# A change to a kernel

A Trainium2 kernel in Tile. Each change is traced through the code before it is run; then its result is given, and at the end why.

## The inputs

From the reference program:

~~~python
D_MODEL = 1024
BATCH = 1
SEQ = 256
DEPTH = 2
N_EVEN = (DEPTH + 1) // 2
N_ODD = DEPTH // 2
D_PLE = 256
EPS = 1e-6
CONV_GROUPS = 8
CONV_GROUP_DIM = 64
CONV_DIM = CONV_GROUPS * CONV_GROUP_DIM
CONV_WIDTH = 3
GMLP_HEADS = 8
GMLP_HEAD_DIM = 64
GMLP_DIM = GMLP_HEADS * GMLP_HEAD_DIM
GMLP_CHUNK = 128
EVEN_IN = 3 * CONV_DIM + 2 * GMLP_DIM
EVEN_MIX = CONV_DIM + GMLP_DIM
MLA_HEADS = 8
MLA_NOPE = 64
MLA_ROPE = 32
MLA_V = 64
MLA_QK = MLA_NOPE + MLA_ROPE
Q_LORA = 384
KV_LORA = 256
ROPE_THETA = 10000.0
ATTN_BLOCK = 128
MLSTM_HEADS = 4
MLSTM_QK = 64
MLSTM_V = 128
MLSTM_CHUNK = 64
ODD_IN = Q_LORA + KV_LORA + MLA_ROPE + 2 * MLSTM_HEADS * MLSTM_QK + 2 * MLSTM_HEADS * MLSTM_V + 2 * MLSTM_HEADS
ODD_MIX = MLA_HEADS * MLA_V + MLSTM_HEADS * MLSTM_V
D_FF = -(-8 * D_MODEL // (3 * 256)) * 256
DEPTH_2 = 1
N_MIXERS = 4
CONV_WIDTH_2 = 31
HGRN_EXPAND = 128
HGRN_HEADS = D_MODEL // HGRN_EXPAND
HGRN_CHUNK = 64
POOL_WINDOWS = (2, 4, 8, 16)
SB_HEADS = 16
def setup_inputs(seed=0):
    out = dict(first_inputs(seed))
    for name, value in second_inputs(seed + 1).items():
        if name != "x":
            out[name + "_2"] = value
    return out
def setup_inputs(seed=0):
    import zlib
    import numpy as np
    out = dict(_drawn_inputs(seed))
    spreads = {}
    factors = {'g_ple': 4.353,
     'ev_g_v': 3.758,
     'od_g_qa': 8.0,
     'od_g_kva': 8.0,
     'od_g_q': 8.0,
     'od_g_k': 8.0,
     'od_g_mh': 4.839,
     'ada_b_2': 5.266,
     'norm_mix_g_2': 8.0,
     'norm_ffn_g_2': 5.127,
     'conv_b_in_2': 8.0,
     'conv_b_dw_2': 8.0,
     'conv_ln_g_2': 8.0,
     'conv_ln_b_2': 8.0,
     'moe_b_rg_2': 8.0,
     'moe_b_re_2': 22.256}
    for name, (base, spread) in spreads.items():
        noise = np.random.default_rng([zlib.crc32(name.encode()), seed]).standard_normal(out[name].shape)
        drawn = base * np.exp(spread * noise) if base else spread * noise
        out[name] = __import__('jax').numpy.asarray(drawn.astype(out[name].dtype))
    for name, factor in factors.items():
        out[name] = (out[name] * factor).astype(out[name].dtype)
    return out
~~~

## The kernel

This version passes the check below. Parts that the changes do not touch are left out, as marked.

~~~python
import math
from contextlib import ExitStack
import concourse.bass as bass
import concourse.tile as tile
from concourse import mybir
from concourse._compat import with_exitstack
F32 = mybir.dt.float32
F32R = mybir.dt.float32r
BF16 = mybir.dt.bfloat16
I32 = mybir.dt.int32
AF = mybir.ActivationFunctionType
ALU = mybir.AluOpType
# ... lines 13 to 23 left out
def kernel_body(ctx, tc, A, out, stop=None):
# ... lines 25 to 30 left out
    ring = ctx.enter_context(tc.tile_pool(name="ring", bufs=4))
    split = ctx.enter_context(tc.tile_pool(name="split", bufs=8, side="right"))
    dram = ctx.enter_context(tc.tile_pool(name="scratch", bufs=1, space=DRAM))
    ps_stack = ExitStack()
    ps = ps_stack.enter_context(tc.tile_pool(name="ps", bufs=1, space=PSUM))
    def psum(tag):
        return ps.tile([128, 512], F32, name=tag, tag=tag, bufs={"mm": 4, "tp": 2, "aux": 2}[tag])
    def act(o, i, f, scale=1.0, bias=0.0, accum_out=None):
        if accum_out is None:
            return S.activation(o, i, f, bias=bias, scale=scale)
        return S.activation(o, i, f, bias=bias, scale=scale, accum_out=accum_out)
    def tt(o, a, b, op, e=None):
        return (e or V).tensor_tensor(o, a, b, op=op)
    def ts(o, a, s1, s2, op0, op1=None, e=None):
        if op1 is None:
            return (e or V).tensor_scalar(o, a, s1, None, op0=op0)
        return (e or V).tensor_scalar(o, a, s1, s2, op0=op0, op1=op1)
    def stt(o, a, s, b, op0, op1, accum_out=None):
        if accum_out is None:
            return V.scalar_tensor_tensor(o, a, s, b, op0=op0, op1=op1)
        return V.scalar_tensor_tensor(o, a, s, b, op0=op0, op1=op1, accum_out=accum_out)
    def red(o, i, op):
        return V.tensor_reduce(o, i, op=op, axis=AX.X)
    MUL, ADD, SUB, MAX, MIN = ALU.mult, ALU.add, ALU.subtract, ALU.max, ALU.min
    BG_EVERY = 12
    count = [0]
    last_due = [0]
    fills = []
    pumping = [False]
    def pump(force=False):
        if pumping[0]:
            return
        pumping[0] = True
        while fills and (force or fills[0][0] <= count[0]):
            fills.pop(0)[1]()
        pumping[0] = False
    def fill(gap, fn):
        due = max(count[0], last_due[0]) + gap
        last_due[0] = due
        fills.append((due, fn))
    def flush():
        pump(force=True)
        last_due[0] = count[0]
    def mm(o, lhsT, rhs, start, stop_):
        T.matmul(o, lhsT, rhs, start=start, stop=stop_)
        if not pumping[0]:
            count[0] += 1
            if background and count[0] >= quiet[0] and count[0] % BG_EVERY == 0:
                background.pop(0)()
            pump()
    def mm3(o, x, w, start, stop_):
        mm(o, x[0], w[0], start, False)
        mm(o, x[0], w[1], False, False)
        mm(o, x[1], w[0], False, stop_)
    seq = [(nk, sum(p_[4] for p_ in parts)) for nk, parts in weight_plan()]
    ADA_FROM = 20
    halves = []
    first_half = []
    for i, (nk, n) in enumerate(seq):
# ... lines 90 to 96 stand in the diff
    background = []
    ada_raw = {}
    ada_steps = []
    def prep(between=None):
        j = at_[0]
        at_[0] += 1
        i, k0, nk = halves[j]
        n = seq[i][1]
        if k0 == 0:
            raws[0] = ring.tile([128, 2048], F32, name="raw", tag="raw")
            pieces = 2 if between else 1
            f = seq[i][0] * n
            for q in range(pieces):
                c = slice(q * f // pieces, (q + 1) * f // pieces)
                SP.dma_start(raws[0][:, c], A["dense"][i, :, c])
            if i >= ADA_FROM and (i - ADA_FROM) * 2 % 7 < 2 and ada_steps:
                ada_load(*ada_steps.pop(0))
        hl = split.tile([128, 2, 1024], F32R, name="hl", tag="hl")
        hi, lo = hl[:, 0, :], hl[:, 1, :]
        f = nk * n
        src = raws[0][:, k0 * n:k0 * n + f]
        act(hi[:, :f], src, AF.Copy)
        tt(lo[:, :f], src, hi[:, :f].bitcast(F32), SUB)
        for k in range(nk):
            ready[i, k0 + k] = j, hi[:, k * n:(k + 1) * n], lo[:, k * n:(k + 1) * n]
    def need(i, k):
# ... lines 123 to 135 stand in the diff
    xTl = xp.tile([128, 2, 8, 128], F32R, name="xTl", tag="xTl")
    ident = const.tile([128, 128], F32, name="ident")
    G.memset(ident, 1.0)
    G.affine_select(out=ident, in_=ident, pattern=[[1, 128]], compare_op=ALU.is_equal, fill=0.0,
                    base=0, channel_multiplier=-1)
    mhalf = const.tile([128, 32], F32, name="mhalf")
    G.memset(mhalf, -0.5)
    upper = const.tile([128, 128], F32, name="upper")
    G.memset(upper, 1.0)
    G.affine_select(out=upper, in_=upper, pattern=[[1, 128]], compare_op=ALU.is_ge, fill=0.0,
                    base=0, channel_multiplier=-1)
    supper = const.tile([128, 128], F32, name="supper")
    G.memset(supper, 1.0)
    G.affine_select(out=supper, in_=supper, pattern=[[1, 128]], compare_op=ALU.is_gt, fill=0.0,
                    base=0, channel_multiplier=-1)
    cmask = const.tile([128, 256], F32, name="cmask")
    G.memset(cmask, 0.0)
    G.affine_select(out=cmask[:, 128:], in_=cmask[:, 128:], pattern=[[-1, 128]], compare_op=ALU.is_ge,
                    fill=NEG, base=0, channel_multiplier=1)
    ones = const.tile([128, 128], F32, name="ones")
    G.memset(ones, 1.0)
    col, ncol = col_plan()
    vc = const.tile([128, ncol], F32, name="vc")
    S.dma_start(vc, A["cols"])
    pos_i = const.tile([128, 2], I32, name="pos_i")
    S.dma_start(pos_i, A["pos"])
    rowp, nrow = row_plan()
    rows = const.tile([128, nrow], F32, name="rows")
    G.dma_start(rows, row_bcast(A["rows"], nrow))
    def row(name):
        o, n = rowp[name]
        return rows[:, o:o + n]
    ws_stack = ExitStack()
    l0 = ws_stack.enter_context(tc.tile_pool(name="l0", bufs=1))
    wsT = l0.tile([128, 8, 128], F32, name="wsT")
    yTh = l0.tile([128, 2, 8, 128], F32R, name="yTh")
    yTl = l0.tile([128, 2, 8, 128], F32R, name="yTl")
    def t512(name, pool, bufs=2):
        return pool.tile([128, 512], F32, name=name, tag=name, bufs=bufs)
    x0T = {}
    for h in range(2):
        for g in range(2):
            x0T[h, g] = t512("cs" if h == 0 else "bs", l0).rearrange("p (k t) -> p k t", k=4)
    G.dma_start(wsT, A["wsT"])
    gv_row = l0.tile([128, 512], F32, name="gv_row")
    G.dma_start(gv_row, row_bcast(A["g_v"], 512))
    ada_row = dram.tile([1, 6 * D], F32, name="ada_row")
    rstd = [None, None]
    junk = const.tile([128, D], BF16, name="junk")
    def power(o, i, n):
        G.tensor_tensor(o, i, mhalf[:, :n], op=ALU.pow)
    def norm_stat(h, want_half=False):
        ss = small.tile([128, 1], F32, name="ss", tag=f"ss{h}")
        act(junk, X[:, h, :], AF.Square, accum_out=ss)
        ms = small.tile([128, 1], F32, name="ms", tag=f"ms{h}")
        ts(ms, ss, 1.0 / D, EPS, MUL, ADD)
        rs = small.tile([128, 2], F32, name="rs", tag=f"rs{h}")
        power(rs[:, 0:1], ms, 1)
        if want_half:
            tt(rs[:, 1:2], rs[:, 0:1], mhalf[:, 0:1], MUL, e=G)
        rstd[h] = rs
    def affine(dst, src, g, sc, bi=None):
        for i in range(4):
            k = 4 * g + i
            act(dst[:, i, :], src[:, i, :], AF.Identity, scale=sc[:, k:k + 1],
                bias=0.0 if bi is None else bi[:, k:k + 1])
    def x_split(h, g, gcol, src, bi=None):
        xf = small.tile([128, 4, 128], F32, name="xf", tag="xf")
        affine(xf, src, g, vc[:, gcol:gcol + 8] if isinstance(gcol, int) else gcol, bi)
        sl = slice(4 * g, 4 * g + 4)
        V.tensor_copy(xTh[:, h, sl, :], xf)
        tt(xTl[:, h, sl, :], xf, xTh[:, h, sl, :].bitcast(F32), SUB)
    def x_transpose(h, g, gcol):
        tp = psum("tp").rearrange("p (k t) -> p k t", k=4)
        for i in range(4):
            k = 4 * g + i
            T.transpose(tp[:, i, :], X[:, h, k * 128:(k + 1) * 128], ident)
        x_split(h, g, gcol, tp)
    def diag_rstd(h):
        dg = small.tile([128, 128], F32, name="dg", tag=f"dg{h}", bufs=1)
        ts(dg, ident, rstd[h][:, 0:1], None, MUL, e=G)
        return dg
    def x_scaled_t(tp, h, g, dg):
        for i in range(4):
            k = 4 * g + i
            T.matmul(tp[:, i, :], X[:, h, k * 128:(k + 1) * 128], dg, start=True, stop=True)
    QUIET = 30
    def boundary(h, gcol, want_half=False, gap=8):
        quiet[0] = count[0] + QUIET
        last_due[0] = count[0]
        fill(gap, lambda: x_transpose(h, 0, gcol))
        fill(3, lambda: x_transpose(h, 1, gcol))
        fill(2, lambda: norm_stat(h, want_half))
    def xw(h, k):
        return xTh[:, h, k, :], xTl[:, h, k, :]
    def half_chunk(pt, n, h, blocks, x_of=xw, k0s=(0, 4), nks=(4, 4), first=True, last=True):
        for bi, w in enumerate(blocks):
            for kk in range(nks[bi]):
                hi, lo = w(kk)
                mm3(pt[:, :n], x_of(h, k0s[bi] + kk), (hi[:, :n], lo[:, :n]),
                    first and bi == 0 and kk == 0,
# ... lines 237 to 246 stand in the diff
        for bi in range(2):
            b = nxt()
            for h in range(2):
                half_chunk(pts[h], n, h, [b], k0s=(4 * bi,), first=bi == 0, last=bi == 1)
                if bi == 1:
                    evac(h, pts[h][:, :n])
    def split_t(dst_hi, dst_lo, tp):
        act(dst_hi, tp, AF.Copy)
        tt(dst_lo, tp, dst_hi.bitcast(F32), SUB)
    def resid(h, n, pt):
        sl = X[:, h, n * 512:(n + 1) * 512]
        tt(sl, sl, pt, ADD)
    def x0_split(h, g):
        SP.dma_start(x0T[h, g], A["xT"][:, h, 4 * g:4 * g + 4, :])
        gcol = col["g_mix"] + 4 * g
        xf = small.tile([128, 4, 128], F32, name="xf", tag="xf")
        for i in range(4):
            ts(xf[:, i, :], x0T[h, g][:, i, :], vc[:, gcol + i:gcol + i + 1], None, MUL)
        sl = slice(4 * g, 4 * g + 4)
        V.tensor_copy(xTh[:, h, sl, :], xf)
        tt(xTl[:, h, sl, :], xf, xTh[:, h, sl, :].bitcast(F32), SUB)
    x0_split(0, 0)
    prep(True)
    x0_split(1, 0)
    prep()
    x0_split(0, 1)
    x0_split(1, 1)
    prep()
    prep()
    for h in range(2):
        SP.dma_start(X[:, h, :], A["x"][0, h * 128:(h + 1) * 128, :])
    for h in range(2):
        norm_stat(h)
    cact = const.tile([128, 8], F32, name="cact")
    def rope_tables():
        lp = small
        posf = lp.tile([128, 2], F32, name="posf", bufs=1)
        V.tensor_copy(posf, pos_i)
        invf = lp.tile([128, 16], F32, name="invf", bufs=1)
        for j in range(16):
            V.memset(invf[:, j:j + 1], float(bass_f32(10000.0 ** (-2.0 * j / 32))))
        ang = lp.tile([128, 2, 16], F32, name="ang", bufs=1)
        for h in range(2):
            ts(ang[:, h, :], invf, posf[:, h:h + 1], None, MUL)
        for q, shift in enumerate((0.25, 0.0)):
            kk = lp.tile([128, 2, 16], F32, name="kk", bufs=1, tag=f"kk{q}")
            ts(kk, ang, 1.0 / (2 * math.pi), shift, MUL, ADD)
            ts(kk, kk, 12582912.0, -12582912.0, ADD, ADD)
            rr = lp.tile([128, 2, 16], F32, name="rr", bufs=1, tag=f"rr{q}")
            stt(rr, kk, -6.28125, ang, MUL, ADD)
            c2 = float(bass_f32(2 * math.pi - 6.28125, 12))
            stt(rr, kk, -c2, rr, MUL, ADD)
            stt(rr, kk, -(2 * math.pi - 6.28125 - c2), rr, MUL, ADD)
            if q == 0:
                ts(rr, rr, math.pi / 2, None, ADD)
            ts(rr, rr, 3.1415925, -3.1415925, MIN, MAX)
            act(kk, rr, AF.Sin)
            for h in range(2):
                for w_, gn in enumerate((row("gq_pe"), row("gk_pe"))):
                    V_dst = rope[:, h, w_, q]
                    if q == 0:
                        tt(V_dst, gn.rearrange("p (a f) -> p a f", a=2),
                           kk[:, h:h + 1, :].to_broadcast([128, 2, 16]), MUL)
                    else:
                        stt(V_dst[:, 0:1, :], gn[:, 16:32].rearrange("p (a f) -> p a f", a=1), -1.0,
                            kk[:, h:h + 1, :], MUL, MUL)
                        tt(V_dst[:, 1:2, :], gn[:, 0:16].rearrange("p (a f) -> p a f", a=1),
                           kk[:, h:h + 1, :], MUL)
    rope = const.tile([128, 2, 2, 2, 2, 16], F32, name="rope")
    gqk = const.tile([96, 1], F32, name="gqk")
    tt(gqk, vc[0:96, col["g_q"]:col["g_q"] + 1], vc[0:96, col["g_k"]:col["g_k"] + 1], MUL)
    tt(wsT, wsT, upper[:, None, :].to_broadcast([128, 8, 128]), MUL)
    ada_acc = {}
    def ada_load(j, half):
        raw = ring.tile([128, 2048], F32, name="raw", tag="raw")
        rv = raw.rearrange("p (k n) -> p k n", n=512)
        SP.dma_start(raw, A["ada"][2 * j + half])
        for kk in range(4):
            background.append(lambda kk=kk: ada_mac(j, 4 * half + kk, rv[:, kk, :]))
    def ada_mac(j, k, w_):
        if k == 0:
            ada_acc[j] = small.tile([128, 512], F32, name="ada_acc", tag="ada_acc", bufs=1)
            ts(ada_acc[j], w_, cact[:, 0:1], None, MUL)
        else:
            stt(ada_acc[j], w_, cact[:, k:k + 1], ada_acc[j], MUL, ADD)
        if k == 7:
            br = small.tile([1, 512], F32, name="ada_b", tag="ada_b", bufs=1)
            G.dma_start(br, A["ada_b"][0:1, 512 * j:512 * (j + 1)])
            background.insert(0, lambda: None)
            background.insert(1, lambda: ada_sum(j, br))
    def ada_sum(j, br):
        pt = psum("aux")
        T.matmul(pt[0:1, :], ones[:, 0:1], ada_acc[j], start=True, stop=True)
        tt(br, pt[0:1, :], br, ADD)
        if j // 2 in (2, 5):
            G.dma_start(ada_row[0:1, 512 * j:512 * (j + 1)], br)
        else:
            background.insert(0, lambda: ada_columns(j, br))
    def ada_columns(j, br):
        pt = psum("aux")
        for i in range(4):
            T.matmul(pt[:, i:i + 1], br[0:1, i * 128:(i + 1) * 128], ones[0:1, 0:1], start=True, stop=True)
        V.tensor_copy(modc[:, 4 * j:4 * j + 4], pt[:, 0:4])
    modc = const.tile([128, 48], F32, name="modc")
    for j in range(12):
        for half in range(2):
            ada_steps.append((j, half))
    mx = l0
    vn = [None, None]
    gu = [None, None]
    cs = [None, None]
    zc = [None, None]
    bs = [None, None]
    zcT = mx.tile([128, 4, 258], F32, name="zcT")
    V.memset(zcT[:, :, 0:2], 0.0)
    cv = mx.tile([128, 4, 256], F32, name="cv")
    def ev_v(h, pt):
        v_ = t512("gv", mx)
        act(v_, pt, AF.Gelu_apprx_tanh, scale=rstd[h][:, 0:1])
        sq = t512("sq", mx, 1)
        tt(sq, v_, v_, MUL)
        st = small.tile([128, 8], F32, name="st8", tag=f"st8{h}")
        red(st, sq.rearrange("p (a d) -> p a d", a=8), ADD)
        ts(st, st, 1.0 / 64, EPS, MUL, ADD)
        r8 = small.tile([128, 8], F32, name="r8", tag=f"r8{h}")
        power(r8, st, 8)
        tt(v_.rearrange("p (a d) -> p a d", a=8), v_.rearrange("p (a d) -> p a d", a=8),
           r8[:, :, None].to_broadcast([128, 8, 64]), MUL)
        vn[h] = v_
# ... lines 376 to 393 left out
        t_ = psum("tp").rearrange("p (k t) -> p k t", k=4)
        for i in range(4):
            T.transpose(t_[:, i, :], src[:, i * 128:(i + 1) * 128], ident)
        split_t(yTh[:, h, k0:k0 + 4, :], yTl[:, h, k0:k0 + 4, :], t_)
    def ev_c(h, pt):
        cs[h] = t512("cs", mx)
        act(cs[h], pt, AF.Identity, scale=rstd[h][:, 0:1])
    def ev_x(h, pt):
        zc[h] = cs[h]
        stt(zc[h], pt, rstd[h][:, 0:1], cs[h], MUL, MUL)
        def tr():
            t_ = psum("tp").rearrange("p (k t) -> p k t", k=4)
            for i in range(4):
                T.transpose(t_[:, i, :], zc[h][:, i * 128:(i + 1) * 128], ident)
            act(zcT[:, :, 2 + 128 * h:130 + 128 * h], t_, AF.Copy)
            if h == 1:
                c0 = col["ev_w_conv"]
                for k in range(4):
                    ts(cv[:, k, :], zcT[:, k, 0:256], vc[:, c0 + k:c0 + k + 1], None, MUL)
                    for j in (1, 2):
                        stt(cv[:, k, :], zcT[:, k, j:j + 256], vc[:, c0 + 4 * j + k:c0 + 4 * j + k + 1],
                            cv[:, k, :], MUL, ADD)
        fill(8, tr)
    def ev_b(h, pt):
        bs[h] = t512("bs", mx)
        act(bs[h], pt, AF.Identity, scale=rstd[h][:, 0:1])
        def tr():
            t_ = psum("tp").rearrange("p (k t) -> p k t", k=4)
            for i in range(4):
                T.transpose(t_[:, i, :], bs[h][:, i * 128:(i + 1) * 128], ident)
            ya = cv[:, :, 128 * h:128 * h + 128]
            tt(ya, t_, ya, MUL)
            act(yTh[:, h, 0:4, :], ya, AF.Copy)
            tt(yTl[:, h, 0:4, :], ya, yTh[:, h, 0:4, :].bitcast(F32), SUB)
        fill(6, tr)
    dense(512, ev_v)
    dense(512, ev_u)
    for h in range(2):
        fill(12, lambda h=h: spatial(h))
    for h in range(2):
        fill(12, lambda h=h: y_transpose(h, yb[h], 4))
    dense(512, ev_c)
    dense(512, ev_x)
    dense(512, ev_b)
    def yw(h, k):
        return yTh[:, h, k, :], yTl[:, h, k, :]
    def out_proj(korder, gcol, yw, want_half=False):
        pts = {}
        for n in range(2):
            b = nxt()
# ... lines 444 to 456 stand in the diff
        ap_ = fs.enter_context(tc.tile_pool(name=f"ffn{l}", bufs=1, reuse_waits="tile"))
        aTh = ap_.tile([128, 2, 22, 128], F32R, name="aTh")
        aTl = ap_.tile([128, 2, 22, 128], F32R, name="aTl", tag="aTl")
        at = {}
        def a_transpose(h, src, k0, nk):
            t_ = psum("tp").rearrange("p (k t) -> p k t", k=4)
            for i in range(nk):
                T.transpose(t_[:, i, :], src[:, i * 128:(i + 1) * 128], ident)
            split_t(aTh[:, h, k0:k0 + nk, :], aTl[:, h, k0:k0 + nk, :], t_[:, :nk, :])
        def ev_gate(h, pt):
            n = pt.shape[1]
            at[h] = t512("at", ap_, 3)
            act(at[h][:, :n], pt, AF.Silu, scale=rstd[h][:, 0:1])
        def ev_up(j, h, pt):
            n = pt.shape[1]
            a_ = at[h]
            stt(a_[:, :n], pt, rstd[h][:, 0:1], a_[:, :n], MUL, MUL)
            fill(8, lambda: a_transpose(h, a_, 4 * j, n // 128))
        for j in range(FULL):
            if l == 0 and j == 1:
                act(cact, vc[:, col["c"]:col["c"] + 8], AF.Silu)
                rope_tables()
            dense(512, ev_gate, by_half=j == 0)
            dense(512, lambda h, pt, j=j: ev_up(j, h, pt))
        def ev_both(h, pt):
            ev_gate(h, pt[:, 0:256])
            ev_up(FULL, h, pt[:, 256:512])
        dense(512, ev_both)
        pT = ap_.tile([128, 2, 2, 128], F32, name="pT", tag="at", bufs=3)
        SP.dma_start(pT, A["pT"][:, l])
        pTh = ap_.tile([128, 2, 2, 128], F32R, name="pTh", tag="at", bufs=3)
        pTl = ap_.tile([128, 2, 2, 128], F32R, name="pTl", tag="at", bufs=3)
        fill(24, lambda: split_t(pTh, pTl, pT))
        def aw(h, k):
            return aTh[:, h, k, :], aTl[:, h, k, :]
        gcol = col["g_ple"] + 8 * l
        for n in range(2):
            pts = [psum("mm"), psum("mm")]
            for bi in range(4):
                b = nxt()
# ... lines 497 to 512 stand in the diff
            for h in range(2):
                pt = psum("mm")
                for kk in range(2):
# ... lines 516 to 521 stand in the diff
                tg = t512("at", ap_, 3)
                act(tg, pt, AF.Tanh, scale=rstd[h][:, 1:2])
                stt(tg, tg, -1.0, pp[h][:, n * 512:(n + 1) * 512], ADD, MUL)
                sl = X[:, h, n * 512:(n + 1) * 512]
                tt(sl, sl, tg, ADD)
                if n == 1:
                    end(h)
            dense(512, ev_ple, by_half=True)
        fs.close()
    def dump():
        flush()
        for h in range(2):
            SP.dma_start(out[0, h * 128:(h + 1) * 128, :], X[:, h, :])
        ps_stack.close()
    ws_stack.close()
    if stop == "mix0":
        return dump()
    ffn_ple(0, lambda h: boundary(h, col["g_mix"] + 8, want_half=True))
    if stop == "ple0":
        return dump()
    def mixer1():
        mst = ExitStack()
        mp = mst.enter_context(tc.tile_pool(name="l1", bufs=1, reuse_waits="tile"))
        gmh = mp.tile([128, 512], F32, name="gmh")
        G.dma_start(gmh, row_bcast(A["g_mh"], 512))
        def b2(name, shape=(128, 512), dt=F32):
            return mp.tile(list(shape), dt, name=name, tag="b2", bufs=15)
        def b3(name):
            return mp.tile([128, 8, 96], F32, name=name, tag="b3", bufs=4)
        mT = mp.tile([128, 4, 256], F32, name="mT")
        kT = mp.tile([96, 8, 256], F32, name="kT")
        qT = [mp.tile([96, 8, 128], F32, name=f"qT{h}") for h in range(2)]
        gz = small.tile([128, 2, 8], F32, name="gz", bufs=1)
        za, ql, kp, mqk, kn, vv, qs, kk, mv, mo = ([None, None] for _ in range(10))
        rq = [None, None]
        stat = [None, None]
        kvh = b2("kvh", (128, 2, 2, 128), F32R)
        kvl = b2("kvl", (128, 2, 2, 128), F32R)
        qlh = [b2(f"qlh{h}", (128, 3, 128), F32R) for h in range(2)]
        qll = [b2(f"qll{h}", (128, 3, 128), F32R) for h in range(2)]
        def sumsq(o, i, n):
            j_ = small.tile([128, 384], BF16, name="junk1", tag="junk1", bufs=1)
            stt(j_[:, :n], i, 1.0, i, MUL, MUL, accum_out=o)
        def lat_t(h, src, n, gcol, dh, dl):
            t_ = psum("tp").rearrange("p (k t) -> p k t", k=4)
            for i in range(n):
                T.transpose(t_[:, i, :], src[:, i * 128:(i + 1) * 128], ident)
            xf = small.tile([128, 4, 128], F32, name="xf", tag="xf")
            for i in range(n):
                act(xf[:, i, :], t_[:, i, :], AF.Identity, scale=vc[:, gcol + i:gcol + i + 1])
            V.tensor_copy(dh, xf[:, :n, :])
            tt(dl, xf[:, :n, :], dh.bitcast(F32), SUB)
        def ev_a(h, pt):
            za[h] = b2(f"za{h}")
# ... lines 576 to 594 left out
        def ev_b(h, pt):
            ql[h] = b2(f"ql{h}")
# ... lines 597 to 634 left out
        def arow(h):
# ... lines 636 to 639 left out
            if h == 0:
                W[0] = [b2("w0a", (128, 2, 128)), b2("w0b", (128, 2, 128))]
                W[1] = [b2("w1a", (128, 2, 256)), b2("w1b", (128, 2, 256))]
# ... lines 643 to 660 left out
        def ev_c(h, pt):
            mqk[h] = b2(f"mqk{h}")
            act(mqk[h], pt, AF.Identity, scale=rstd[h][:, 0:1])
            def tr():
                t_ = psum("tp").rearrange("p (k t) -> p k t", k=4)
                for i in range(4):
                    T.transpose(t_[:, i, :], mqk[h][:, i * 128:(i + 1) * 128], ident)
                act(mT[:, :, h * 128:(h + 1) * 128], t_, AF.Copy)
            fill(8, tr)
        def norm8(src, n, name):
            sq = b2("sq8", (128, 8, n))
            tt(sq, src, src, MUL)
            st = small.tile([128, 8], F32, name="st8", tag="st8" + name)
            red(st, sq, ADD)
            ts(st, st, 1.0 / n, EPS, MUL, ADD)
            r8 = small.tile([128, 8], F32, name="r8", tag="r8" + name)
            power(r8, st, 8)
            return r8[:, :, None].to_broadcast([128, 8, n])
        def head_t(h, src, g, dst, scale=None):
            t_ = psum("tp").rearrange("p (k t) -> p k t", k=4)
            for i in range(4):
                T.transpose(t_[0:96, i, :], src[:, 4 * g + i, :], ident)
            if scale is None:
                act(dst, t_[0:96], AF.Copy)
            else:
                act(dst, t_[0:96], AF.Identity, scale=scale)
        def do_k(h):
            r8 = norm8(kn[h], 64, f"k{h}")
            kk[h] = b3(f"kk{h}")
            tt(kk[h][:, :, 0:64], kn[h], r8, MUL)
            V.tensor_copy(kk[h][:, :, 64:96], kp[h].to_broadcast([128, 8, 32]))
            for g in range(2):
                fill(8 - 4 * g, lambda g=g: head_t(h, kk[h], g, kT[:, 4 * g:4 * g + 4, h * 128:(h + 1) * 128]))
        def do_q(h):
            qn, qp = qs[h][:, :, 0:64], qs[h][:, :, 64:96]
            r8 = norm8(qn, 64, f"q{h}")
            tt(qn, qn, r8, MUL)
            r8 = norm8(qp, 32, f"p{h}")
            tt(qp, qp, r8, MUL)
            qr = b2("qr", (128, 8, 32))
            rope_apply(qr, qp, 0, h, 8)
            V.tensor_copy(qp, qr)
            for g in range(2):
                fill(8 - 4 * g, lambda g=g: head_t(h, qs[h], g, qT[h][:, 4 * g:4 * g + 4, :], gqk))
        def ev_v(h, pt):
            mv[h] = b2(f"mv{h}")
            act(mv[h], pt, AF.Identity, scale=rstd[h][:, 0:1])
        def ev_o(h, pt):
            mo[h] = b2(f"mo{h}")
            act(mo[h], pt, AF.Tanh, scale=rstd[h][:, 1:2])
# ... lines 711 to 717 stand in the diff
                pt = psum("mm")
                for k in range(2):
                    mm3(pt, (kvh[:, h, k, :], kvl[:, h, k, :]),
                        tuple(t_[:, n * 512:(n + 1) * 512] for t_ in b(k)), k == 0, k == 1)
                pv = pt.rearrange("p (a d) -> p a d", a=4)
# ... lines 723 to 729 stand in the diff
                pt = psum("mm")
                half_chunk(pt, 384, h, [b[n]], x_of=lambda h, k: (qlh[h][:, k, :], qll[h][:, k, :]),
                           k0s=(0,), nks=(3,))
# ... lines 733 to 738 stand in the diff
        qk_scale = 96 ** -0.5
        def s1(g):
            h, hd, n = banks[g]
            w_ = 128 * (h + 1)
            pt = psum("aux").rearrange("p (a k) -> p a k", a=n)
            for i in range(n):
                T.matmul(pt[:, i, :], qT[h][:, hd + i, :], kT[:, hd + i, 0:w_], start=True, stop=True)
            P[g] = b2("P", (128, n, w_))
            m_ = cmask[:, 256 - w_:256] if h else cmask[:, 128:256]
            stt(P[g], pt, qk_scale, m_[:, None, :].to_broadcast([128, n, w_]), MUL, ADD)
            mx_ = small.tile([128, 4], F32, name="mx_", tag="mx_")
            red(mx_[:, :n], P[g], MAX)
            ts(mx_[:, :n], mx_[:, :n], -1.0, None, MUL)
            for i in range(n):
                act(P[g][:, i, :], P[g][:, i, :], AF.Exp, bias=mx_[:, i:i + 1],
                    accum_out=rsum[h][:, hd + i:hd + i + 1])
        def s2(g):
            t_ = psum("tp").rearrange("p (k t) -> p k t", k=4)
            pf = P[g].rearrange("p a k -> p (a k)")
            for i in range(4):
                T.transpose(t_[:, i, :], pf[:, i * 128:(i + 1) * 128], ident)
            PT[g] = b2("PT", (128, 4, 128))
            act(PT[g], t_, AF.Copy)
        def s3(g):
            h, hd, n = banks[g]
            if hd == 0:
                pvt[h] = psum("mm")
            nk = h + 1
            for i in range(n):
                for k in range(nk):
                    T.matmul(pvt[h][:, (hd + i) * 64:(hd + i + 1) * 64], PT[g][:, i * nk + k, :],
                             vv[k][:, hd + i, :], start=k == 0, stop=k == nk - 1)
        def s4(h):
            V.reciprocal(rsum[h], rsum[h])
            y_ = b2("yc", (128, 8, 64))
            tt(y_, pvt[h].rearrange("p (a d) -> p a d", a=8), rsum[h][:, :, None].to_broadcast([128, 8, 64]), MUL)
            pvt["y", h] = y_
        def y_tr(h, src, k0):
            t_ = psum("tp").rearrange("p (k t) -> p k t", k=4)
            for i in range(4):
                T.transpose(t_[:, i, :], src[:, i * 128:(i + 1) * 128], ident)
            split_t(xTh[:, h, k0:k0 + 4, :], xTl[:, h, k0:k0 + 4, :], t_)
        mbanks = [(0, 0), (0, 1), (1, 0), (1, 1)]
        den = [small.tile([128, 4], F32, name="den", tag=f"den{h}", bufs=1) for h in range(2)]
        def m1(g):
            h, s_ = mbanks[g]
            w_ = 128 * (h + 1)
            pt = psum("aux")[:, :2 * w_].rearrange("p (a k) -> p a k", a=2)
            for a in range(2):
                T.matmul(pt[:, a, :], mT[64 * s_:64 * s_ + 64, a, h * 128:(h + 1) * 128],
# ... lines 789 to 793 left out
        def m2(g):
# ... lines 795 to 800 left out
            swT[g] = b2("swT", (128, n, 128))
# ... lines 802 to 812 left out
        def m4(h):
# ... lines 814 to 819 left out
            hm = b2("hm", (128, 4, 128))
# ... lines 821 to 823 left out
            sq = b2("sqm", (128, 4, 128))
# ... lines 825 to 881 left out
    def preload(n):
        while len(moe_w) < min(n, 6 * NEXP):
# ... lines 884 to 886 left out
            if s_ < 4:
                t_ = ring.tile([128, 2048], F32, name="raw", tag="raw")
# ... lines 889 to 893 left out
            moe_w.append(t_)
# ... lines 895 to 901 left out
    wcv = cu.tile([128, 256], F32, name="wcv")
    G.dma_start(wcv, A["w_conv"])
    wsh = wcv.rearrange("p (m n) -> p m n", m=8)
    onesd = cp.tile([128, 128], F32, name="onesd")
    G.memset(onesd, 1.0 / D)
    mu = psum("aux")
    eye = cu.tile([128, 32], F32, name="eye")
    red(eye, ident.rearrange("p (j c) -> p c j", j=4), ADD)
    UW = 288
    def conv_mm(pt, w, c0, h):
        if h is None:
            o, hs = pt.rearrange("p (h t) -> p h t", h=2), slice(0, 2)
        else:
            o, hs = pt[:, h * 128:(h + 1) * 128], h
        for k in range(8):
            wk = w(k)
            for i, (w_, x_) in enumerate(((0, xTh), (0, xTl), (1, xTh))):
                mm(o, wk[w_][:, c0:c0 + 128], x_[:, hs, k, :], k == 0 and i == 0, k == 7 and i == 2)
    u4, taps, upair = {}, {}, {}
    def conv_taps_w(m):
        taps[m] = cu.tile([128, 32, 32], F32, name="taps", tag="taps", bufs=3)
        tt(taps[m], wsh[:, m, :, None].to_broadcast([128, 32, 32]),
           eye[:, None, :].to_broadcast([128, 32, 32]), MUL, e=G)
    def conv_u(m, pt):
        cb = col["conv_b_in_2"]
        sg = cu.tile([128, 256], F32, name="sg", tag="sg", bufs=2)
        act(sg, pt[:, 256:512], AF.Sigmoid, bias=vc[:, cb + 8 + m:cb + 9 + m])
        q, i = divmod(m, 2)
        if i == 0:
            upair[q] = cu.tile([128, 2, UW], F32, name="u", tag="u", bufs=2)
            G.memset(upair[q][:, :, 0:30], 0.0)
            G.memset(upair[q][:, :, 286:UW], 0.0)
        u = upair[q]
        stt(u[:, i, 30:286], pt[:, 0:256], vc[:, cb + m:cb + m + 1], sg, ADD, MUL)
        if i == 0:
            return
        ud = dram.tile([2, 128, UW], F32, name="ud", tag="ud", bufs=4)
        G.dma_start(ud.rearrange("m c s -> c m s"), u)
        u4[q] = cu.tile([128, 8, 284], F32, name="u4", tag="u4", bufs=2)
        for j in range(4):
            G.dma_start(u4[q][32 * j:32 * j + 32],
                        bass.AP(tensor=ud.tensor, offset=ud.offset + j,
                                ap=[[UW, 32], [32 * UW, 8], [1, 284]]))
    def conv_pe(m):
        pt = psum("mm")
        for i in range(8):
            for g in range(4):
                T.matmul(pt[32 * g:32 * g + 32, 0:256], taps[m][:, 8 * g + i, :],
                         u4[m // 2][:, 4 * (m % 2) + g, 4 * i:4 * i + 256], start=i == 0, stop=i == 7)
        c0 = col["conv_b_dw_2"]
# ... lines 952 to 958 stand in the diff
        if h == 1:
            conv_x(1, 0)
            conv_x(1, 1)
        for m in range(2):
            conv_mm(p01[m], w01[m], 0, h)
# ... lines 964 to 974 stand in the diff
    plan = [("i", 2), ("i", 3), ("c", 0), ("c", 1), ("i", 4), ("m", 0), ("m", 1), ("i", 5), ("c", 2), ("c", 3), ("i", 6),
            ("m", 2), ("m", 3), ("i", 7), ("c", 4), ("c", 5), ("m", 4), ("m", 5), ("c", 6), ("c", 7), ("m", 6), ("m", 7)]
    for what, m in plan:
        if what == "i":
            conv_in_proj(m)
        elif what == "c":
            conv_pe(m)
            if m < 5:
                conv_taps_w(m + 3)
        else:
            conv_mean(m, m == 0, m == 7)
    ustk.close()
    while at_[0] < len(halves):
        prep()
    wring = ctx.enter_context(tc.tile_pool(name="wring", bufs=4, reuse_waits="tile"))
    preload(8)
    ss_c = psum("aux")
    sq = [None, None]
    for q in range(2):
        ms = slice(4 * q, 4 * q + 4)
        tt(yc[:, ms, :], yc[:, ms, :], mu[:, None, 0:256].to_broadcast([128, 4, 256]), SUB)
        sq[q] = cp.tile([128, 4, 256], F32, name="sq", tag="sq", bufs=2)
        act(sq[q], yc[:, ms, :], AF.Square)
    for h in range(2):
        for m in range(8):
            T.matmul(ss_c[:, h:h + 1], sq[m // 4][:, m % 4, h * 128:(h + 1) * 128], ones[:, 0:1],
                     start=m == 0, stop=m == 7)
    lv = small.tile([128, 2], F32, name="lv", bufs=1)
    ts(lv, ss_c[:, 0:2], 1.0 / D, EPS, MUL, ADD)
    lr = small.tile([128, 2], F32, name="lr", bufs=1)
    power(lr, lv, 2)
    rb = psum("tp")
    for h in range(2):
        T.transpose(rb[:, h * 128:(h + 1) * 128], lr[:, h:h + 1].to_broadcast([128, 128]), ident)
    cg, cb = col["conv_ln_g_2"], col["conv_ln_b_2"]
    for m in range(8):
        y = yc[:, m, :]
        tt(y, y, rb[:, 0:256], MUL)
        act(y, y, AF.Silu, scale=vc[:, cg + m:cg + m + 1], bias=vc[:, cb + m:cb + m + 1])
        y2 = y.rearrange("p (h t) -> p h t", h=2)
        act(xTh[:, :, m, :], y2, AF.Copy)
        tt(xTl[:, :, m, :], y2, xTh[:, :, m, :].bitcast(F32), SUB)
    moe_dg = [None, None]
    for n in range(2):
        def ev_co(h, pt, n=n):
            t_ = cp.tile([128, 512], F32, name="co", tag="co", bufs=2)
            tt(t_, pt, g1row[:, n * 512:(n + 1) * 512], MUL)
            resid(h, n, t_)
            if n == 1:
                norm_stat(h)
                moe_dg[h] = diag_rstd(h)
# ... lines 1026 to 1064 left out
    def rtile(name, *shape, pool=rt):
        return pool.tile([128] + list(shape), F32, name=name)
# ... lines 1067 to 1132 left out
    before = rtile("before", 32, pool=moe)
# ... lines 1134 to 1173 left out
    def down(hid, weights, n_e, before=lambda h: None):
# ... lines 1175 to 1182 left out
        py = [pbank("w"), pbank("w")]
# ... lines 1184 to 1283 left out
def weight_plan():
    plan = []
    def cols(name, l, ks, spans):
        for c0, n in spans:
            for k0, nk in ks:
                plan.append((nk, [(name, l, k0, c0, n)]))
    def ffn_ple(l):
# ... lines 1291 to 1293 left out
        for k0, nk in K8:
            plan.append((nk, [("w_gate", l, k0, 512 * FULL, 256), ("w_up", l, k0, 512 * FULL, 256)]))
# ... lines 1296 to 1302 left out
    for k0, nk in K8:
        plan.append((nk, [("od_w_in", 0, k0, 384, 288), ("od_w_in", 0, k0, 2208, 8)]))
# ... lines 1305 to 1311 left out
    for m in range(8):
        plan.append((8, [("conv_w_in_2", 0, 0, 128 * m, 128), ("conv_w_in_2", 0, 0, 1024 + 128 * m, 128)]))
# ... lines 1314 to 1330 left out
def lay_out(I):
# ... lines 1332 to 1354 left out
    return {
# ... lines 1356 to 1364 left out
        "ada": np.asarray(I["ada_w_2"])[0].reshape(2, 4, 128, 12, 512).transpose(3, 0, 2, 1, 4).reshape(24, 128, 2048),
# ... lines 1366 to 1391 left out
~~~

## The check

Each version is built for the chip and then run in the instruction-level simulator with its race detector on. The run must end, and the outputs must be finite and agree with the reference within bounds. A version can fail by a data race, a semaphore race, a deadlock, NaN or inf, wrong values, a read of memory that it has not written, or a refusal by the build. The simulator fills memory that was never written with NaN and refuses most reads of bytes that still belong to an earlier tile. Tile gives a tile its slot at its first write; tiles of one tag take their slots in the order in which the code first writes them, while other ready work may be reordered; a deadlock over slots is found when the kernel is built.

## Change 1, to the kernel above

~~~diff
--- before.py
+++ after.py
@@ -90,7 +90,8 @@
         first_half.append(len(halves))
         per = {512: 2, 296: 2, 384: 2, 1024: 1, 256: 4}[n]
         halves += [(i, k0, min(per, nk - k0)) for k0 in range(0, nk, per)]
-    AHEAD = 4
+    AHEAD = 7
+    hold = []
     raws, ready = {}, {}
     at_ = [0, 0]
     quiet = [0]
@@ -123,13 +124,14 @@
         while (i, k) not in ready:
             prep()
         j, hi, lo = ready[i, k]
-        if count[0] >= quiet[0]:
-            while at_[0] <= min(j + AHEAD, len(halves) - 1):
-                prep()
+        if count[0] >= quiet[0] and at_[0] <= min(min([j] + hold) + AHEAD, len(halves) - 1):
+            prep()
         return hi, lo
-    def nxt():
+    def nxt(kept=False):
         i = at_[1]
         at_[1] += 1
+        if kept:
+            hold.append(first_half[i])
         return lambda k: need(i, k)
     X = xp.tile([128, 2, D], F32, name="X")
     xTh = xp.tile([128, 2, 8, 128], F32R, name="xTh", tag="xTh")
@@ -237,10 +239,12 @@
                     last and bi == len(blocks) - 1 and kk == nks[bi] - 1)
     def dense(n, evac, by_half=False):
         if by_half:
-            blocks = [nxt(), nxt()]
+            blocks = [nxt(True), nxt(True)]
             for h in range(2):
                 pt = psum("mm")
                 half_chunk(pt, n, h, blocks)
+                if h == 1:
+                    hold.clear()
                 evac(h, pt[:, :n])
             return
         pts = [psum("mm"), psum("mm")]
@@ -444,13 +448,14 @@
             for h in range(2):
                 pts[n, h] = psum("mm")
                 half_chunk(pts[n, h], 512, h, [b], x_of=yw, k0s=(korder[0],), nks=(4,), last=False)
-        b2 = [nxt(), nxt()]
+        b2 = [nxt(True), nxt(True)]
         flush()
         for h in range(2):
             for n in range(2):
                 half_chunk(pts[n, h], 512, h, [b2[n]], x_of=yw, k0s=(korder[1],), nks=(4,), first=False)
                 resid(h, n, pts[n, h])
             boundary(h, gcol, want_half)
+        hold.clear()
     out_proj((4, 0), col["g_ffn"], yw)
     def ffn_ple(l, end, mid=None):
         fs = ExitStack()
@@ -497,16 +502,17 @@
                 for h in range(2):
                     half_chunk(pts[h], 512, h, [b], x_of=aw, k0s=(DOWN_K[bi][0],), nks=(DOWN_K[bi][1],),
                                first=bi == 0, last=False)
-            b2 = [nxt(), nxt()]
+            b2 = [nxt(True), nxt(True)]
             for h in range(2):
                 half_chunk(pts[h], 512, h, b2, x_of=aw, k0s=(DOWN_K[4][0], DOWN_K[5][0]), nks=(4, 4),
                            first=False)
                 resid(h, n, pts[h])
                 if n == 1:
                     boundary(h, gcol, want_half=True)
+            hold.clear()
         ppt = ap_.tile([128, 2, D], F32, name="pp", tag="aTl")
         pp = [ppt[:, h, :] for h in range(2)]
-        b = nxt()
+        b = nxt(True)
         if mid is not None:
             mid()
         for n in range(2):
@@ -516,6 +522,7 @@
                     mm3(pt, (pTh[:, h, kk, :], pTl[:, h, kk, :]),
                         tuple(t_[:, n * 512:(n + 1) * 512] for t_ in b(kk)), kk == 0, kk == 1)
                 act(pp[h][:, n * 512:(n + 1) * 512], pt, AF.Copy, scale=-0.5)
+        hold.clear()
         flush()
         for n in range(2):
             def ev_ple(h, pt, n=n):
@@ -711,7 +718,7 @@
         dense(296, ev_a, by_half=True)
         dense(384, ev_b)
         dense(512, ev_c)
-        b = nxt()
+        b = nxt(True)
         for h in range(2):
             kn[h], vv[h] = b2(f"kn{h}", (128, 8, 64)), b2(f"vv{h}", (128, 8, 64))
             for n in range(2):
@@ -723,7 +730,8 @@
                 act(kn[h][:, 4 * n:4 * n + 4, :], pv[:, :, 0:64], AF.Identity, scale=rq[h][:, 0:1])
                 act(vv[h][:, 4 * n:4 * n + 4, :], pv[:, :, 64:128], AF.Identity, scale=rq[h][:, 0:1])
             do_k(h)
-        b = [nxt(), nxt()]
+        hold.clear()
+        b = [nxt(True), nxt(True)]
         for h in range(2):
             qs[h] = b3(f"qs{h}")
             for n in range(2):
@@ -733,6 +741,7 @@
                 act(qs[h][:, 4 * n:4 * n + 4, :], pt[:, :384].rearrange("p (a d) -> p a d", a=4),
                     AF.Identity, scale=rq[h][:, 2:3])
             do_q(h)
+        hold.clear()
         rsum = [small.tile([128, 8], F32, name="rsum", tag=f"rsum{h}", bufs=1) for h in range(2)]
         banks = [(0, 0, 4), (0, 4, 4), (1, 0, 2), (1, 2, 2), (1, 4, 2), (1, 6, 2)]
         P, PT, pvt, sw, swT = {}, {}, {}, {}, {}
@@ -952,7 +961,7 @@
         act(yc[:, m, :], pt[:, 0:256], AF.Identity, bias=vc[:, c0 + m:c0 + m + 1])
     def conv_mean(m, first, last):
         T.matmul(mu[:, 0:256], onesd, yc[:, m, :], start=first, stop=last)
-    w01 = [nxt(), nxt()]
+    w01 = [nxt(True), nxt(True)]
     p01 = [psum("mm"), psum("mm")]
     for h in range(2):
         flush()
@@ -964,11 +973,13 @@
             conv_mm(p01[m][:, 256:512], w01[m], 128, h)
             if h == 1:
                 conv_u(m, p01[m])
+    hold.clear()
     def conv_in_proj(m):
-        w = nxt()
+        w = nxt(True)
         pt = psum("mm")
         conv_mm(pt[:, 0:256], w, 0, None)
         conv_mm(pt[:, 256:512], w, 128, None)
+        hold.clear()
         conv_u(m, pt)
     for m in range(3):
         conv_taps_w(m)
~~~

### Trace

1. Hunks in diff order.
- `AHEAD` goes from 4 to 7 and a list `hold` appears. This governs how many `hl` slots (pool `split`, bufs=8) are prepared ahead.
- `need` makes at most one look-ahead `prep()` per call, capped by `min([j] + hold) + AHEAD`. `nxt(True)` records `first_half[i]`.
- `dense(by_half)`, the tail of `out_proj`, the tail of the down projection, the `pp` block, the two kv/q blocks, `w01` and `conv_in_proj` hold their blocks and clear the list afterwards.
- No shape, PSUM tag or DMA is edited. What moves is when `prep` runs, and with it the `raw` DMAs, the `hl` splits and the call `ada_load(*ada_steps.pop(0))`.

2. New names: is `first_half[i]` filled before `nxt` uses it? `first_half.append(len(halves))` runs once per block of `seq` before any `nxt`. `hold` is created before `need` and `nxt`; `need` only reads it and `nxt` only mutates it, so no rebinding arises. `min([j] + hold)` is a plain list sum. These names are sound.

3. Held blocks against the eight `hl` slots. For `by_half` on 512 columns the halves are f..f+3 and the cap is f+7, which makes f..f+7, eight tiles. The second pass over f therefore never competes with half f+8. `w01` (n=256, nk=8, four k each) is also four halves, and the q blocks (n=384, nk=3) are two halves each. The demand loop `while (i, k) not in ready: prep()` ignores `hold`, but it only fetches a half that is read at once. Eight slots suffice.

4. Unheld `dense`: block halves j, j+1, with h=0 and then h=1. At kk=2 the index is j+1, so the cap is j+8, whose `hl` takes the slot of j. If prep(j+8) is emitted during h=0, the h=1 matmuls on j come later in the code. Is there a cycle? The writer of j+8 waits for those matmuls. They read `hl` j and `xTh`/`xTl` and write their own `pts[1]`, and nothing among them reads half j+8. So the printed lines give a delay and no cycle.

5. The other effect of `prep` is the adaLN load: `if i >= ADA_FROM and (i - ADA_FROM) * 2 % 7 < 2 and ada_steps: ada_load(...)`, with ADA_FROM = 20. `ada_load` appends four `ada_mac` lambdas to `background`. `ada_mac` with k=0 runs `ts(ada_acc[j], w_, cact[:, 0:1], None, MUL)`, so it reads `cact`. The only printed write of `cact` is `act(cact, vc[:, col["c"]:col["c"] + 8], AF.Silu)` in `ffn_ple(0)`, at j == 1, before that iteration's dense calls. Does the longer look-ahead pull the load in front of that write?

6. Block numbering, following the order of `nxt` calls. The five even-mixer dense calls use blocks 0-9 and `out_proj` uses 10-13. In the FFN, gate j=0 uses 14, 15; up j=0 uses 16, 17; gate j=1 uses 18, 19; up j=1 uses 20, 21. Each is 512 columns with nk=4 and per=2, so block b owns halves 2b and 2b+1. Block 20 begins at half 40. The write of `cact` is emitted after block 17 (halves 34, 35) and before block 18 (half 36).

7. The version before the change: the cap is j+4. The last half before the write is 35, with cap 39. Half 40 is first allowed at j=36, in block 18, after the `cact` write. ADA_FROM = 20 fits AHEAD = 4 exactly.

8. The changed version, run by hand.
- Start: four halves are prepared and `quiet` is 0. Block 0 makes eight `need` calls, so the look-ahead soon sits at its cap.
- `out_proj`: `b2` holds 24 and 26, so the cap is 31. Block 11 already allowed 23+7 = 30, and half 31 follows at h=0. `at_[0]` is then 32.
- Counted matmuls: five dense calls of 48 make 240, and `out_proj` adds 96, giving 336. Fills run with `pumping` set and do not count. The second `boundary` sets `quiet` to 336 + 30 = 366.
- Gate j=0 (halves 28-31, cap 35): h=0 takes the count to 360. h=1 kk=2 begins at 366, so look-ahead resumes. Six calls remain, and four of them prepare halves 32-35. `at_[0]` is 36 and the count ends at 384.
- Up j=0, block 16, h=0: kk=0, 1 (j=32, cap 39) prepare 36, 37; kk=2, 3 (j=33, cap 40) prepare 38, 39. `at_[0]` is 40 and the count is 396.
- Block 16, h=1: kk=0, 1 have cap 39 and prepare nothing; the count reaches 402. At kk=2, j=33, the cap is 40 and `40 <= 40` holds, so `prep()` takes half 40: i=20, k0=0, (20-20)*2 % 7 = 0 < 2. `ada_load(0, 0)` runs, and `background` holds four macs.

9. Do the macs wait for `cact`? `mm` pops when `count[0] >= quiet[0] and count[0] % BG_EVERY == 0`. The six matmuls of kk=2, 3 bring the count to 408 = 12·34, and 408 >= 366, so `ada_mac(0, 0, ...)` is emitted there. Block 17 pops the second and third macs at 420 and 432. Only afterwards does j == 1 emit the write of `cact`.

10. Could a dependency rescue the order? The read comes first in the code, so no earlier write of `cact` exists for it to follow. The later Silu activation is a write after a read and may not move in front. `cact = const.tile([128, 8], F32, name="cact")` writes nothing, and no memset of it is printed. The scalar operand of `ada_mac` therefore names bytes that nobody has written. Even a small slip in the count would still leave a multiple of 12 among the 24 matmuls of block 17, so the finding does not hang on the exact number.

11. Remaining places, briefly. Ring `raw` has bufs=4: a raw tile taken after the ada raw may wait for the macs, which read `rv`, `cact` and `ada_acc` and no later `hl`, so no cycle shows. The final `while at_[0] < len(halves): prep()` leaves four output blocks, eight halves, for eight slots. The `mid()` called while the `pp` block is held is not shown.

12. Weighing. The slot arithmetic the change protects holds up, with one harmless overrun in unheld blocks. The fault met first, on every schedule, is the adaLN multiply that reads `cact` three macs before the tile's first write. The expected form is a read of never-written memory. Since a tile gets its slot at its first write, the builder might instead stop on the unplaced tile or a slot cycle. The forecast is a failure by unwritten read.

Verdict before the run: it reads memory that it has not written, or goes out of bounds (chance of passing: 4 in 100).

### Result

The version read memory that it had not written, or went out of bounds.

~~~text
RuntimeError: Attempt to read data for sbuf tensor cact_182 (id: 43) accessed memory that's uninitialized
~~~

## Trying a fix

Steps 8 to 10 found this fault: `cact_182` in the message is the `cact` tile that `ada_mac` reads before its first write. A repair must put the Silu write ahead of every adaLN load; beside the tile's creation it holds for any `AHEAD`, which stays at 7.

~~~diff
--- before.py
+++ after.py
@@ -283,4 +283,5 @@
         norm_stat(h)
     cact = const.tile([128, 8], F32, name="cact")
+    act(cact, vc[:, col["c"]:col["c"] + 8], AF.Silu)
     def rope_tables():
         lp = small
@@ -480,5 +481,4 @@
         for j in range(FULL):
             if l == 0 and j == 1:
-                act(cact, vc[:, col["c"]:col["c"] + 8], AF.Silu)
                 rope_tables()
             dense(512, ev_gate, by_half=j == 0)
~~~

The Silu write depends only on `vc`, whose DMA is issued earlier, and it now precedes all dense calls, so every `ada_mac` follows it. No tile or byte is added. What remains in the code is the ninth `hl` half in unheld blocks, and adaLN raws sharing the four-slot ring under the longer look-ahead. Both look like delays and not cycles, so a pass is likelier than not. Chance of passing: 77 in 100.

The patched version passed the check.

The run confirms the cure in the simulator; it was not run on a chip. `AHEAD` and the holds stay, and the early loads keep their place. "must put the Silu write ahead of every adaLN load" is too strong: `ada_load` reads no `cact`, and only the multiplies have to follow. `ADA_FROM = 22` would start at half 44, past the 42 reached before the old write; whether all 24 loads then fit rests on left-out lines.

## Why change 1 failed

The deciding rule comes from the code and the message: dependencies follow program order, so a later write cannot feed an earlier read. Before the change the cap j + 4 reached half 39 at j = 35, so no adaLN multiply was queued before the write.

A chip would be harmed too, by the code: the early products would use whatever bytes lay in the tile (not run).

The trace in hindsight. Steps 7 to 10 decided it, and their counts hold when recounted.

Step 4's "a delay and no cycle" was already borne out by the failing run: it stopped only at the read in the simulator, and a deadlock over slots is found when the kernel is built. The patched version keeps the overrun: in block 17, h=0, j = 35 allows half 42, which takes the slot of half 34 before the h=1 matmuls on 34 are emitted. It passed, so no slot deadlock arose there, and step 11's ring argument met no contradiction. Step 11's "four output blocks, eight halves" rests on `weight_plan` lines left out. Step 12's doubt about a slot stop is settled: the message is the plain uninitialized read.

To carry over. When a look-ahead depth grows, recount at which consumer index each side effect hung on the prefetch (here `ada_load`) now fires, and check that the operands of the work it queues are written earlier in the code.
